# A change to a kernel

A Trainium2 kernel in Tile for eight cores. Each change is traced through the code before it is run; then its result is given, and at the end why.

## The inputs

From the reference program:

~~~python
D_MODEL = 1024
BATCH = 1
SEQ = 1024
DEPTH = 1
DEC_BATCH = 1
DEC_SEQ = 1024
PAST_LEN = 128
HEAD_DIM = 64
HEADS_PER_GROUP = 4
ATTN_PATTERNS = ((128, 1), (512, 4), (2048, 16))
N_ATTN_HEADS = HEADS_PER_GROUP * len(ATTN_PATTERNS)
ATTN_WIDTH = N_ATTN_HEADS * HEAD_DIM
ATTN_OUT_WIDTH = HEADS_PER_GROUP * HEAD_DIM
ROPE_DIM = HEAD_DIM // 4
ROPE_THETA = 500000.0
POOL_WINDOWS = (2, 4, 8, 16)
POOL_WIDTH = D_MODEL // 2
POOL_GROUP = POOL_WIDTH // len(POOL_WINDOWS)
IN_WIDTH = POOL_WIDTH + 3 * ATTN_WIDTH
D_FF = -(-8 * D_MODEL // (3 * 256)) * 256
BLOCK_Q = 64
NORM_EPS = 1e-6
kernel_name = "gated_pool_dilated_attn_encoder"
_drawn_inputs = setup_float32
def setup_float32(seed: int = 0) -> dict:
    key = jax.random.key(0)
    ks = jax.random.split(key, 18)
    f32 = jnp.float32
    def dense(k, shape, fan_in):
        return jax.random.normal(k, shape, f32) * (fan_in ** -0.5)
    def gain(k, shape):
        return 1.0 + 0.05 * jax.random.normal(k, shape, f32)
    return {
        "x_prompt": jax.random.normal(ks[0], (BATCH, SEQ, D_MODEL), f32),
        "x_sample": jax.random.normal(ks[1], (DEC_BATCH, DEC_SEQ, D_MODEL), f32),
        "norm_mix": gain(ks[2], (DEPTH, D_MODEL)),
        "w_in": dense(ks[3], (DEPTH, D_MODEL, IN_WIDTH), D_MODEL),
        "pool_maps": dense(ks[4], (DEPTH, len(POOL_WINDOWS), POOL_GROUP, POOL_GROUP), POOL_GROUP),
        "pool_scale": gain(ks[5], (DEPTH, POOL_WIDTH)),
        "w_up_pool": dense(ks[6], (DEPTH, POOL_WIDTH, D_MODEL), POOL_WIDTH),
        "w_up_attn": dense(ks[7], (DEPTH, ATTN_OUT_WIDTH, D_MODEL), ATTN_OUT_WIDTH),
        "w_gate": dense(ks[8], (DEPTH, D_MODEL, 2 * D_MODEL), D_MODEL),
        "b_gate": 0.02 * jax.random.normal(ks[9], (DEPTH, 2 * D_MODEL), f32),
        "w_out": dense(ks[10], (DEPTH, D_MODEL, D_MODEL), D_MODEL),
        "norm_ffn": gain(ks[11], (DEPTH, D_MODEL)),
        "w_ffn_gate": dense(ks[12], (DEPTH, D_MODEL, D_FF), D_MODEL),
        "w_ffn_up": dense(ks[13], (DEPTH, D_MODEL, D_FF), D_MODEL),
        "w_ffn_down": dense(ks[14], (DEPTH, D_FF, D_MODEL), D_FF),
        "norm_final": gain(ks[15], (D_MODEL,)),
    }
def setup_float32(seed=0):
    import zlib
    import numpy as np
    out = dict(_drawn_inputs(seed))
    spreads = {}
    factors = {'b_gate': 8.0}
    for name, (base, spread) in spreads.items():
        noise = np.random.default_rng([zlib.crc32(name.encode()), seed]).standard_normal(out[name].shape)
        drawn = base * np.exp(spread * noise) if base else spread * noise
        out[name] = __import__('jax').numpy.asarray(drawn.astype(out[name].dtype))
    for name, factor in factors.items():
        out[name] = (out[name] * factor).astype(out[name].dtype)
    return out
def setup_inputs():
    return {k: jnp.asarray(v).astype(jnp.bfloat16) for k, v in setup_float32(0).items()}
~~~

## The kernel

This version passes the check below.

~~~python
import numpy as np
import ml_dtypes
import concourse.bass as bass
from concourse import mybir
from concourse.kernels.custom_comms.mesh import (
    tile_mesh_allgather_device,
    tile_mesh_alltoall_device,
)
BF = mybir.dt.bfloat16
F32 = mybir.dt.float32
ACT = mybir.ActivationFunctionType
ALU = mybir.AluOpType
GROUPS = [list(range(8))]
EPS = 1e-6
NEG = -1e30
def input_shard_spec():
    return {}
def _tables():
    half = 8
    inv = (500000.0 ** (-np.arange(half, dtype=np.float32) / half)).astype(np.float32)
    ang = np.arange(1024, dtype=np.float32)[:, None] * inv[None, :]
    cos, sin = np.cos(ang).T, np.sin(ang).T
    c = np.ones((128, 1024), np.float32)
    s = np.zeros((128, 1024), np.float32)
    rot = np.zeros((128, 128), np.float32)
    for b in (0, 64):
        c[b : b + 8] = cos
        c[b + 8 : b + 16] = cos
        s[b : b + 8] = sin
        s[b + 8 : b + 16] = sin
        for e in range(8):
            rot[b + e + 8, b + e] = -1.0
            rot[b + e, b + e + 8] = 1.0
    q = np.arange(128)[:, None]
    k = np.arange(256)[None, :]
    mid = np.where((k >= q) & (k <= q + 128), 0.0, NEG)
    first = np.where(np.abs(k - q) <= 64, 0.0, NEG)
    last = np.where(np.abs(k - 128 - q) <= 64, 0.0, NEG)
    k2 = np.arange(128)[None, :]
    m2 = np.where((q % 2) == (k2 % 2), 0.0, NEG)
    ident = np.eye(128)
    pos = np.arange(1024)
    icnt = np.zeros((4, 1024), np.float32)
    for i, w in enumerate((2, 4, 8, 16)):
        lo = np.clip(pos - w // 2, 0, 1024)
        hi = np.clip(pos + w // 2, 0, 1024)
        icnt[i] = 1.0 / (hi - lo).astype(np.float32)
    bf = ml_dtypes.bfloat16
    return (
        ident.astype(bf),
        np.concatenate([rot, mid, first, last, m2], axis=1).astype(bf),
        np.concatenate([c, s], axis=1).astype(bf),
        icnt,
    )
def kernel(tc, ins, outs):
    nc = tc.nc
    pid = nc.partition_id()
    E = mybir.EngineType
    with tc.manual_schedule(engines={E.PE, E.SP, E.Activation, E.DVE}):
        _body(tc, nc, pid, ins, outs)
def _body(tc, nc, pid, ins, outs):
    hh = pid & 3
    seq = pid >> 2
    idn_np, pack_np, cs_np, icnt_np = _tables()
    idn_d = nc.inline_tensor(idn_np)
    pack_d = nc.inline_tensor(pack_np)
    cs_d = nc.inline_tensor(cs_np)
    icnt_d = nc.inline_tensor(icnt_np)
    w_in = ins["w_in"][0]
    xs_d = (ins["x_prompt"][0], ins["x_sample"][0])
    with (
        tc.sbuf_pool(name="const", bufs=1) as cp,
        tc.sbuf_pool(name="act", bufs=1) as ap,
        tc.sbuf_pool(name="work", bufs=2) as wp,
        tc.sbuf_pool(name="wring", bufs=1) as rp,
        tc.tile_pool(name="dram", bufs=1, space=bass.MemoryType.DRAM) as dp,
        tc.psum_pool(name="ps", bufs=1) as pp,
    ):
        def bank(tag, dt=F32, shape=(128, 512)):
            return pp.tile(list(shape), dt, name="ps" + tag, tag=tag, bufs=2)
        def wtile(nm):
            return rp.tile([128, 4096], BF, name=nm, tag="wring", bufs=7)
        e_ctx = tc.sbuf_pool(name="early", bufs=1)
        ep = e_ctx.__enter__()
        warm = cp.tile([128, 1], F32, name="warm")
        nc.vector.memset(warm[:], 0.0)
        x_seq = [ep.tile([128, 2, 1024], BF, name=f"x_seq{i}", tag=f"X{i}") for i in range(4)]
        def load_x(x):
            for i in range(4):
                nc.sync.dma_start(x_seq[i][:], x[256 * i : 256 * i + 256, :].rearrange("(t p) f -> p t f", p=128))
        with tc.If(seq < 1) as arm:
            load_x(xs_d[0])
        with arm.Else():
            load_x(xs_d[1])
        wqkv = ep.tile([128, 8, 9, 64], BF, name="wqkv", tag="W")
        wq_src = w_in[:, 512:2816].rearrange(
            "(kt p) (t g hd e) -> p kt t g (hd e)", p=128, t=3, g=3, hd=4
        )
        col = hh * 64
        def wq_load(eng, sl, t, g):
            eng.dma_start(wqkv[:, :, sl, :], wq_src[:, :, t, g, bass.ds(col, 64)])
        idn = cp.tile([128, 128], BF, name="idn")
        nc.scalar.dma_start(idn[:], idn_d[:, :])
        ident = idn[:, 0:128]
        vrow = cp.tile([32, 128], BF, name="vrow")
        nc.scalar.dma_start(vrow[0:8, :], ins["norm_mix"][0].rearrange("(m p) -> m p", p=128))
        for g in range(3):
            wq_load(nc.scalar, 6 + g, 2, g)
        nc.scalar.dma_start(vrow[8:16, :], ins["norm_ffn"][0].rearrange("(m p) -> m p", p=128))
        nc.scalar.dma_start(vrow[16:32, :], ins["b_gate"][0].rearrange("(m p) -> m p", p=128))
        nc.scalar.activation(warm[:], warm[:], ACT.Exp)
        wq_load(nc.sync, 2, 0, 2)
        wq_load(nc.sync, 3, 1, 2)
        pack = cp.tile([128, 1024], BF, name="pack")
        nc.sync.dma_start(pack[:], pack_d[:, :])
        rotm = pack[:, 0:128]
        m_mid, m_first, m_last = (pack[:, 128 + 256 * i : 384 + 256 * i] for i in range(3))
        m2 = pack[:, 896:1024]
        cs = ep.tile([128, 2048], BF, name="cs")
        nc.sync.dma_start(cs[:], cs_d[:, :])
        wq_load(nc.sync, 0, 0, 0)
        wq_load(nc.sync, 1, 0, 1)
        wq_load(nc.sync, 4, 1, 0)
        wq_load(nc.sync, 5, 1, 1)
        xo = ap.tile([128, 2, 1024], BF, name="xo")
        for a in range(2):
            nc.sync.dma_start(xo[:, a, :], xs_d[a][bass.ds(pid * 128, 128), :])
        wpool = ep.tile([128, 8, 128], BF, name="wpool")
        nc.sync.dma_start(
            wpool[:],
            w_in.rearrange("(kt p) c -> p kt c", p=128)[:, :, bass.ds(hh * 128, 128)],
        )
        icnt = ep.tile([128, 1024], F32, name="icnt")
        nc.sync.dma_start(icnt[:], icnt_d[bass.ds(hh, 1), :].partition_broadcast(128))
        pmap = ep.tile([128, 128], BF, name="pmap")
        nc.sync.dma_start(
            pmap[:],
            ins["pool_maps"][0].rearrange("g c d -> (g c) d")[bass.ds(hh * 128, 128), :],
        )
        pscale = cp.tile([128, 1], BF, name="pscale")
        nc.sync.dma_start(
            pscale[:], ins["pool_scale"].rearrange("o (c u) -> (o c) u", u=1)[bass.ds(hh * 128, 128), :]
        )
        wg_src = ins["w_gate"][0].rearrange("(kt p) c -> p kt c", p=128)
        wg, wo = [], []
        def load_wg(i):
            t = wtile("wg")
            nc.sync.dma_start(
                t[:].rearrange("p (kt c) -> p kt c", kt=8), wg_src[:, :, 512 * i : 512 * i + 512]
            )
            wg.append(t)
        wo_src = ins["w_out"][0].rearrange("(kt p) c -> p kt c", p=128)
        def load_wo(i):
            t = wtile("wo")
            nc.sync.dma_start(
                t[:].rearrange("p (kt c) -> p kt c", kt=8), wo_src[:, :, 512 * i : 512 * i + 512]
            )
            wo.append(t)
        wua = ap.tile([128, 2, 1024], BF, name="wua")
        gfin = cp.tile([128, 1024], BF, name="gfin")
        load_wg(0)
        load_wg(1)
        neghalf = cp.tile([128, 1], F32, name="neghalf")
        nc.gpsimd.memset(neghalf[:], -0.5)
        def rstd(ss_ap):
            v = wp.tile([128, 1], F32, name="rv", tag="rv", bufs=4)
            r = wp.tile([128, 1], F32, name="rr", tag="rr", bufs=4)
            nc.gpsimd.tensor_scalar(v[:], ss_ap, 1.0 / 1024, EPS, op0=ALU.mult, op1=ALU.add)
            nc.gpsimd.tensor_tensor(r[:], v[:], neghalf[:], op=ALU.pow)
            return r
        def sumsq(x_ap, dst):
            junk = wp.tile([128, 1024], BF, name="junk", tag="junk", bufs=2)
            nc.scalar.activation(junk[:, 0 : x_ap.shape[1]], x_ap, ACT.Square, accum_out=dst)
        def diag_of(r):
            d = wp.tile([128, 128], BF, name="diag", tag="diag", bufs=3)
            nc.vector.tensor_scalar(d[:], ident, r[:], None, op0=ALU.mult)
            return d
        def scaled_T(x_ap, d, gT, dst):
            for q in range(2):
                ps = bank("A", F32, (128, 4, 128))
                for kt in range(4):
                    c0 = 128 * (4 * q + kt)
                    nc.tensor.matmul(ps[:, kt, :], lhsT=x_ap[:, c0 : c0 + 128], rhs=d[:], start=True, stop=True)
                nc.vector.tensor_tensor(
                    dst[:, 4 * q : 4 * q + 4, :], ps[:],
                    gT[:, 4 * q : 4 * q + 4].unsqueeze(2).to_broadcast([128, 4, 128]), op=ALU.mult,
                )
        hT = ep.tile([128, 8, 1024], BF, name="hT")
        hO = ap.tile([128, 8, 256], BF, name="hO")
        vtok = ep.tile([128, 8, 3, 64], BF, name="vtok")
        vd = dp.tile([1024, 3, 64], BF, name="vd")
        ss_all = cp.tile([128, 12], F32, name="ss_all")
        gv = cp.tile([128, 32], F32, name="gv")
        gmT, gfT = gv[:, 0:8], gv[:, 8:16]
        bgh = gv[:, 16:32]
        q01 = ep.tile([128, 1024], BF, name="q01")
        k01 = ep.tile([128, 1024], BF, name="k01")
        q2 = ep.tile([64, 1024], BF, name="q2")
        k2 = ep.tile([64, 1024], BF, name="k2")
        def norm_start(i):
            src = x_seq[i // 2][:, i % 2, :] if i < 8 else xo[:, i - 8, :]
            sumsq(src, ss_all[:, i : i + 1])
            return src, diag_of(rstd(ss_all[:, i : i + 1]))
        def vproj(i):
            pv = bank("B")
            for kt in range(8):
                nc.tensor.matmul(
                    pv[:, 0:192], lhsT=hT[:, kt, i * 128 : i * 128 + 128], rhs=wqkv[:, kt, 6:9, :],
                    start=kt == 0, stop=kt == 7,
                )
            nc.scalar.copy(vtok[:, i], pv[:, 0:192].rearrange("p (g e) -> p g e", g=3))
        rope_pending = []
        def qk_mm(hf, c):
            s0 = (0, 4, 2)[c]
            sl = slice(512 * hf, 512 * hf + 512)
            ps = bank("M")
            for kt in range(8):
                nc.tensor.matmul(
                    ps[:], lhsT=wqkv[:, kt, s0 : s0 + 2, :].rearrange("p a e -> p (a e)"), rhs=hT[:, kt, sl],
                    start=kt == 0, stop=kt == 7,
                )
            qb = ep.tile([128, 512], BF, name="qb", tag="qb", bufs=2)
            nc.scalar.copy(qb[:], ps[:])
            rope_pending.append((hf, c, qb))
        def rope():
            hf, c, qb = rope_pending.pop(0)
            sl = slice(512 * hf, 512 * hf + 512)
            pr = bank("C")
            nc.tensor.matmul(pr[:], lhsT=rotm, rhs=qb[:], start=True, stop=True)
            t1 = ep.tile([128, 512], BF, name="t1", tag="t1", bufs=2)
            t2 = ep.tile([128, 512], BF, name="t2", tag="t2", bufs=2)
            nc.vector.tensor_tensor(t1[:], qb[:], cs[:, sl], op=ALU.mult)
            nc.vector.tensor_tensor(t2[:], pr[:], cs[:, 1024 + 512 * hf : 1536 + 512 * hf], op=ALU.mult)
            if c == 2:
                nc.vector.tensor_tensor(q2[:, sl], t1[0:64], t2[0:64], op=ALU.add)
                nc.vector.tensor_tensor(k2[:, sl], t1[64:128], t2[64:128], op=ALU.add)
            else:
                nc.vector.tensor_tensor((q01, k01)[c][:, sl], t1[:], t2[:], op=ALU.add)
        vflat = vd[:].rearrange("n g e -> n (g e)")
        def vstore(hf):
            nc.sync.dma_start(
                vflat[512 * hf : 512 * hf + 512, :].rearrange("(t p) c -> p t c", p=128),
                vtok[:, 4 * hf : 4 * hf + 4].rearrange("p t g e -> p t (g e)"),
            )
        ones = ep.tile([128, 512], BF, name="ones")
        nc.gpsimd.memset(ones[:], 1.0)
        st = [norm_start(0), norm_start(1)]
        gps = bank("B", BF, (128, 1024))
        nc.tensor.transpose(gps[:, 0:32], vrow[:], ident[0:32, 0:32])
        nc.vector.tensor_copy(gv[:, 0:16], gps[:, 0:16])
        nc.vector.tensor_scalar(bgh, gps[:, 16:32], 0.5, None, op0=ALU.mult)
        after = {
            5: [lambda: qk_mm(0, 2)],
            6: [rope, lambda: qk_mm(0, 0)],
            7: [rope, lambda: qk_mm(0, 1)],
        }
        for i in range(8):
            src, d = st.pop(0)
            scaled_T(src, d, gmT, hT[:, :, i * 128 : i * 128 + 128])
            st.append(norm_start(i + 2))
            if i > 0:
                vproj(i - 1)
            if i == 4:
                vstore(0)
                load_wg(2)
            for fn in after.get(i, ()):
                fn()
        vproj(7)
        vstore(1)
        v0 = ep.tile([128, 7, 64], BF, name="v0")
        nc.gpsimd.tensor_copy(v0[0:64], vtok[64:128, 0:7, 0, :])
        nc.gpsimd.tensor_copy(v0[64:128], vtok[0:64, 1:8, 0, :])
        v2 = ep.tile([128, 8, 64], BF, name="v2")
        nc.sync.dma_start(v2[:], vd[:, 2, :].rearrange("(i c) e -> i c e", c=8))
        v1 = ep.tile([128, 4, 2, 64], BF, name="v1")
        for b in range(2):
            nc.sync.dma_start(
                v1[:, :, b, :], vd[512 * b : 512 * b + 512, 1, :].rearrange("(p r) e -> p r e", r=4)
            )
        load_wg(3)
        wup = wtile("wup")
        nc.sync.dma_start(
            wup[:].rearrange("p (kt c) -> p kt c", kt=4),
            ins["w_up_pool"][0].rearrange("(kt p) c -> p kt c", p=128),
        )
        qk_mm(1, 2)
        rope()
        src, d = st.pop(0)
        scaled_T(src, d, gmT, hO[:, :, 0:128])
        qk_mm(1, 0)
        rope()
        src, d = st.pop(0)
        scaled_T(src, d, gmT, hO[:, :, 128:256])
        qk_mm(1, 1)
        u = ep.tile([128, 1024], F32, name="u", tag="X1")
        cum = ep.tile([128, 1048], F32, name="cum", tag="X0")
        nc.vector.memset(cum[:, 0:9], 0.0)
        pscale_f = cp.tile([128, 1], F32, name="pscale_f")
        nc.gpsimd.tensor_copy(pscale_f[:], pscale[:])
        def pool_mm(hf):
            ps = bank("M")
            for kt in range(8):
                nc.tensor.matmul(
                    ps[:], lhsT=wpool[:, kt, :], rhs=hT[:, kt, 512 * hf : 512 * hf + 512],
                    start=kt == 0, stop=kt == 7,
                )
            nc.scalar.copy(u[:, 512 * hf : 512 * hf + 512], ps[:])
        def pool_scan(hf):
            nc.vector.tensor_tensor_scan(
                cum[:, 9 + 512 * hf : 521 + 512 * hf], ones[:], u[:, 512 * hf : 512 * hf + 512],
                initial=0.0 if hf == 0 else cum[:, 520:521], op0=ALU.mult, op1=ALU.add,
            )
        pool_mm(0)
        rope()
        rope()
        pool_mm(1)
        pool_scan(0)
        pool_scan(1)
        nc.vector.tensor_copy(cum[:, 1033:1041], cum[:, 1032:1033].to_broadcast([128, 8]))
        w2 = nc.s_assert_within(
            ((hh & 1) + 1) * (((hh >> 1) * 3) + 1), 1, 8,
            skip_runtime_bounds_check_because="a power of two picked by two bits of the core index",
        )
        w2c = nc.s_assert_within(8 - w2, 0, 7, skip_runtime_bounds_check_because="w2 is 1 to 8")
        df = ep.tile([128, 1024], F32, name="df", tag="X2")
        pooled = ep.tile([128, 1024], BF, name="pooled")
        nc.vector.tensor_tensor(
            df[:], cum[:, bass.ds(w2 + 8, 1024)], cum[:, bass.ds(w2c, 1024)], op=ALU.subtract
        )
        nc.vector.tensor_tensor(df[:], df[:], icnt[:], op=ALU.mult)
        nc.vector.tensor_tensor(pooled[:], df[:], u[:], op=ALU.subtract)
        mixp = ep.tile([128, 8, 128], BF, name="mixp")
        def pool_map(hf):
            ps = bank("M")
            nc.tensor.matmul(ps[:], lhsT=pmap[:], rhs=pooled[:, 512 * hf : 512 * hf + 512], start=True, stop=True)
            nc.scalar.activation(
                mixp[:, 4 * hf : 4 * hf + 4, :].rearrange("p t c -> p (t c)"), ps[:], ACT.Copy, scale=pscale_f[:]
            )
        th = ap.tile([128, 16, 256], BF, name="th")
        ga = ap.tile([128, 8, 256], BF, name="ga")
        pmx = ap.tile([128, 8, 128], BF, name="pmx")
        def gate(m):
            wv = wg[m // 4][:].rearrange("p (kt c) -> p kt c", kt=8)
            ps = bank("M")
            for kt in range(8):
                nc.tensor.matmul(
                    ps[:, 0:256], lhsT=wv[:, kt, 128 * (m % 4) : 128 * (m % 4) + 128], rhs=hO[:, kt, :],
                    start=kt == 0, stop=kt == 7,
                )
            nc.scalar.activation(th[:, m, :], ps[:, 0:256], ACT.Tanh, bias=bgh[:, m : m + 1], scale=0.5)
        def a_up(m):
            wupv = wup[:].rearrange("p (kt c) -> p kt c", kt=4)
            pmv = pmx[:].rearrange("p (a g) t -> p g a t", a=2)
            ps = bank("M")
            for kt in range(4):
                nc.tensor.matmul(
                    ps[:, 0:256], lhsT=wupv[:, kt, 128 * m : 128 * m + 128], rhs=pmv[:, kt],
                    start=kt == 0, stop=kt == 3,
                )
            nc.vector.scalar_tensor_tensor(
                ga[:, m, :], th[:, m, :], 1.0, ps[:, 0:256], op0=ALU.add, op1=ALU.mult
            )
        og = [ep.tile([128, 8, 66], F32, name=f"og{g}") for g in range(3)]
        jobs = []
        q2v = q2[:].rearrange("e (i c) -> e c i", c=8)
        k2v = k2[:].rearrange("e (i c) -> e c i", c=8)
        for c in range(8):
            jobs.append((2, c, q2v[:, c], k2v[:, c], m2, [v2[:, c, :]]))
        q1v = q01[64:128, :].rearrange("e (j r) -> e r j", r=4)
        k1v = k01[64:128, :].rearrange("e (j r) -> e r j", r=4)
        for r in range(4):
            for b in range(2):
                jobs.append(
                    (1, r * 2 + b, q1v[:, r, 128 * b : 128 * b + 128], k1v[:, r, :], (m_first, m_last)[b],
                     [v1[:, r, 0, :], v1[:, r, 1, :]])
                )
        for i in range(8):
            q_ap = q01[0:64, 128 * i : 128 * i + 128]
            if i == 0:
                jobs.append((0, i, q_ap, k01[0:64, 0:256], m_first, [vtok[:, 0, 0, :], vtok[:, 1, 0, :]]))
            elif i == 7:
                jobs.append((0, i, q_ap, k01[0:64, 768:1024], m_last, [vtok[:, 6, 0, :], vtok[:, 7, 0, :]]))
            else:
                jobs.append(
                    (0, i, q_ap, k01[0:64, 128 * i - 64 : 128 * i + 192], m_mid, [v0[:, i - 1, :], v0[:, i, :]])
                )
        pes, pTs = {}, {}
        po_now = [None]
        def at_S(j):
            g, t, q_ap, k_ap, mask, _ = jobs[j]
            n = mask.shape[1]
            ps = bank("B")
            nc.tensor.matmul(ps[:, 0:n], lhsT=q_ap, rhs=k_ap, start=True, stop=True)
            sm = ep.tile([128, 256], F32, name="sm", tag="sm", bufs=3)
            nm = og[g][:, t, 65:66]
            nc.vector.tensor_tensor_reduce(
                sm[:, 0:n], ps[:, 0:n], mask, scale=-0.125, scalar=1e38, op0=ALU.add, op1=ALU.min, accum_out=nm
            )
            pe = ep.tile([128, 256], BF, name="pe", tag="pe", bufs=3)
            nc.scalar.activation(
                pe[:, 0:n], sm[:, 0:n], ACT.Exp, bias=nm, scale=-1.0, accum_out=og[g][:, t, 64:65]
            )
            pes[j] = pe
        def at_T(j):
            n = len(jobs[j][5])
            pe = pes.pop(j)
            tp = bank("A", BF, (128, 8, 128))
            for i in range(n):
                nc.tensor.transpose(tp[:, i, :], pe[:, 128 * i : 128 * i + 128], ident)
            pT = ep.tile([128, 2, 128], BF, name="pT", tag="pT", bufs=3)
            nc.vector.tensor_copy(pT[:, 0:n, :], tp[:, 0:n, :])
            pTs[j] = pT
        def at_AV(j):
            g, t, _, _, _, vs = jobs[j]
            pT = pTs.pop(j)
            if j % 4 == 0:
                po_now[0] = bank("C", F32, (128, 4, 64))
            po = po_now[0]
            for i, v in enumerate(vs):
                nc.tensor.matmul(po[:, j % 4, :], lhsT=pT[:, i, :], rhs=v, start=i == 0, stop=i == len(vs) - 1)
            if j % 4 == 3:
                nc.scalar.copy(og[g][:, t - 3 : t + 1, 0:64], po[:])
        scr = [None, dp.tile([1024, 66], F32, name="scr1"), dp.tile([1024, 66], F32, name="scr2")]
        tg = [og[0], ep.tile([128, 8, 66], F32, name="t1g"), ep.tile([128, 8, 66], F32, name="t2g")]
        def to_tokens(g):
            if g == 2:
                nc.sync.dma_start(scr[2][:].rearrange("(i c) e -> i c e", c=8), og[2][:])
            else:
                s1v = scr[1][:].rearrange("(b p r) e -> p r b e", b=2, r=4)
                o1v = og[1][:].rearrange("p (r b) e -> p r b e", b=2)
                for b in range(2):
                    nc.sync.dma_start(s1v[:, :, b, :], o1v[:, :, b, :])
            nc.sync.dma_start(tg[g][:], scr[g][:].rearrange("(t p) e -> p t e", p=128))
        m12 = ep.tile([128, 8, 66], F32, name="m12")
        def combine(eng, xs, out_nm, out_den, out_o, n, last):
            nc.vector.tensor_tensor(out_nm, xs[0][2], xs[1][2], op=ALU.min)
            w = wp.tile([128, 2, 8], F32, name="cw", tag="cw", bufs=2)
            for i in range(2):
                eng.tensor_tensor(w[:, i, 0:n], out_nm, xs[i][2], op=ALU.subtract)
            nc.scalar.activation(w[:, :, 0:n], w[:, :, 0:n], ACT.Exp)
            dd = wp.tile([128, 2, 8], F32, name="cd", tag="cd", bufs=2)
            for i in range(2):
                eng.tensor_tensor(dd[:, i, 0:n], w[:, i, 0:n], xs[i][1], op=ALU.mult)
            eng.tensor_tensor(out_den, dd[:, 0, 0:n], dd[:, 1, 0:n], op=ALU.add)
            if last:
                nc.vector.reciprocal(out_den, out_den)
                for i in range(2):
                    eng.tensor_tensor(w[:, i, 0:n], w[:, i, 0:n], out_den, op=ALU.mult)
            big = ep.tile([128, 2, 8, 64], F32, name="big", tag="big", bufs=2)
            for i in range(2):
                eng.tensor_tensor(
                    big[:, i, 0:n], xs[i][0], w[:, i, 0:n].unsqueeze(2).to_broadcast([128, n, 64]), op=ALU.mult
                )
            eng.tensor_tensor(out_o, big[:, 0, 0:n], big[:, 1, 0:n], op=ALU.add)
        def parts_of(t, lo, hi):
            return (t[:, lo:hi, 0:64], t[:, lo:hi, 64], t[:, lo:hi, 65])
        mrg = ep.tile([128, 8, 64], BF, name="mrg")
        fin = ep.tile([128, 2, 8], F32, name="fin")
        def pre_merge():
            combine(
                nc.gpsimd, [parts_of(tg[1], 0, 8), parts_of(tg[2], 0, 8)],
                m12[:, :, 65], m12[:, :, 64], m12[:, :, 0:64], 8, False,
            )
        def merge(hf):
            lo, hi = 4 * hf, 4 * hf + 4
            combine(
                nc.vector, [parts_of(tg[0], lo, hi), parts_of(m12, lo, hi)],
                fin[:, 0, lo:hi], fin[:, 1, lo:hi], mrg[:, lo:hi, :], 4, True,
            )
        gates = list(range(16))
        NJ = len(jobs)
        fill = {}
        for j in range(NJ + 3):
            if j < NJ:
                at_S(j)
            if 0 <= j - 2 < NJ:
                at_T(j - 2)
            if 0 <= j - 3 < NJ:
                at_AV(j - 3)
            if j == 10:
                nc.sync.dma_start(wua[:], ins["w_up_attn"][0].rearrange("(kt p) c -> p kt c", p=128))
                to_tokens(2)
                load_wo(0)
            if j == 18:
                to_tokens(1)
                load_wo(1)
                nc.sync.dma_start(gfin[:], ins["norm_final"][:].unsqueeze(0).partition_broadcast(128))
            if j == 7:
                pool_map(0)
            elif j == 8:
                pool_map(1)
                tile_mesh_alltoall_device(tc, pmx[:], mixp[:], replica_groups=GROUPS)
            elif j % 3 != 2 and len(gates) > 2:
                gate(gates.pop(0))
            if j == NJ:
                pre_merge()
        merge(0)
        merge(1)
        mrv = ap.tile([128, 8, 64], BF, name="mrv")
        tile_mesh_alltoall_device(tc, mrv[:], mrg[:], replica_groups=GROUPS)
        e_ctx.__exit__(None, None, None)
        l_ctx = tc.sbuf_pool(name="late", bufs=1, reuse_waits="tile")
        lp = l_ctx.__enter__()
        fg_src = ins["w_ffn_gate"][0].rearrange("(kt p) c -> p kt c", p=128)
        fu_src = ins["w_ffn_up"][0].rearrange("(kt p) c -> p kt c", p=128)
        fgu = []
        def load_fgu(j):
            t = wtile("fgu")
            tv = t[:].rearrange("p (u kt c) -> p u kt c", u=2, kt=8)
            nc.sync.dma_start(tv[:, 0], fg_src[:, :, 256 * j : 256 * j + 256])
            nc.sync.dma_start(tv[:, 1], fu_src[:, :, 256 * j : 256 * j + 256])
            fgu.append(tv)
        fd_src = ins["w_ffn_down"][0].rearrange("(ft p) c -> p ft c", p=128)
        fd = []
        load_fgu(0)
        load_fgu(1)
        for m in gates:
            gate(m)
        for m in range(8):
            a_up(m)
        mT = ap.tile([128, 2, 256], BF, name="mT")
        tp = bank("A", BF, (128, 8, 128))
        for a in range(2):
            for kt in range(2):
                nc.tensor.transpose(
                    tp[:, kt * 2 + a, :],
                    mrv[:, 4 * a + 2 * kt : 4 * a + 2 * kt + 2, :].rearrange("p s e -> p (s e)"),
                    ident,
                )
        nc.vector.tensor_copy(mT[:].rearrange("p k t -> p (k t)"), tp[:, 0:4, :].rearrange("p a t -> p (a t)"))
        for j in range(2, 11):
            load_fgu(j)
        for j in range(6):
            n = 4 if j < 5 else 2
            t = lp.tile([128, n, 1024], BF, name=f"fd{j}")
            nc.sync.dma_start(t[:], fd_src[:, 4 * j : 4 * j + n, :])
            fd.append(t)
        mixT = lp.tile([128, 8, 256], BF, name="mixT")
        for m in range(8):
            ps = bank("MC"[m % 2])
            for kt in range(2):
                nc.tensor.matmul(
                    ps[:, 0:256], lhsT=wua[:, kt, 128 * m : 128 * m + 128], rhs=mT[:, kt, :],
                    start=kt == 0, stop=kt == 1,
                )
            gb = wp.tile([128, 256], BF, name="gb", tag="gb", bufs=3)
            nc.vector.scalar_tensor_tensor(
                gb[:], th[:, 8 + m, :], 1.0, ps[:, 0:256], op0=ALU.add, op1=ALU.mult
            )
            nc.vector.tensor_tensor(mixT[:, m, :], gb[:], ga[:, m, :], op=ALU.add)
        x2 = lp.tile([128, 2, 1024], F32, name="x2")
        x2b = lp.tile([128, 2, 1024], BF, name="x2b")
        h2T = lp.tile([128, 8, 256], BF, name="h2T")
        sf = cp.tile([128, 2, 3], F32, name="sf")
        dg = []
        def w_out(a, hf, kts, ps):
            wv = wo[hf][:].rearrange("p (kt c) -> p kt c", kt=8)
            for kt in kts:
                nc.tensor.matmul(
                    ps[:], lhsT=mixT[:, kt, 128 * a : 128 * a + 128], rhs=wv[:, kt, :],
                    start=kt == 0, stop=kt == 7,
                )
        def resid(a, hf, ps):
            sl = slice(512 * hf, 512 * hf + 512)
            for dst in (x2b, x2):
                nc.vector.scalar_tensor_tensor(
                    dst[:, a, sl], ps[:], 0.5, xo[:, a, sl], op0=ALU.mult, op1=ALU.add
                )
            sumsq(x2b[:, a, sl], sf[:, a, hf : hf + 1])
        def norm2(a):
            nc.gpsimd.tensor_tensor(sf[:, a, 2:3], sf[:, a, 0:1], sf[:, a, 1:2], op=ALU.add)
            dg.append(diag_of(rstd(sf[:, a, 2:3])))
        for hf in range(2):
            ps = bank("MC"[hf])
            w_out(0, hf, range(8), ps)
            resid(0, hf, ps)
        norm2(0)
        ps = bank("M")
        w_out(1, 0, range(8), ps)
        resid(1, 0, ps)
        ps = bank("C")
        w_out(1, 1, range(4), ps)
        scaled_T(x2b[:, 0, :], dg[0], gfT, h2T[:, :, 0:128])
        w_out(1, 1, range(4, 8), ps)
        resid(1, 1, ps)
        norm2(1)
        actT = lp.tile([128, 22, 256], BF, name="actT")
        def ffn_block(f, t0, t1):
            n = t1 - t0
            tv = fgu[f // 2]
            cl = slice(128 * (f % 2), 128 * (f % 2) + 128)
            pg = bank("MC"[f % 2])
            for w in range(2):
                for kt in range(8):
                    nc.tensor.matmul(
                        pg[:, 256 * w : 256 * w + n], lhsT=tv[:, w, kt, cl], rhs=h2T[:, kt, t0:t1],
                        start=kt == 0, stop=kt == 7,
                    )
            sg = wp.tile([128, 256], BF, name="sg", tag="sg", bufs=3)
            nc.scalar.activation(sg[:, 0:n], pg[:, 0:n], ACT.Silu)
            nc.vector.tensor_tensor(actT[:, f, t0:t1], pg[:, 256 : 256 + n], sg[:, 0:n], op=ALU.mult)
        for f in range(4):
            if f == 3:
                scaled_T(x2b[:, 1, :], dg[1], gfT, h2T[:, :, 128:256])
            ffn_block(f, 0, 128)
        for f in range(4):
            ffn_block(f, 128, 256)
        for f in range(4, 22):
            ffn_block(f, 0, 256)
        for a in range(2):
            x3 = lp.tile([128, 1024], F32, name="x3", tag="x3", bufs=1)
            xg = lp.tile([128, 1024], F32, name="xg", tag="xg", bufs=1)
            y = wp.tile([128, 1024], BF, name="y", tag="y", bufs=2)
            s3 = wp.tile([128, 3], F32, name="s3", tag="s3", bufs=2)
            for hf in range(2):
                ps = bank("MC"[hf])
                for f in range(22):
                    nc.tensor.matmul(
                        ps[:], lhsT=actT[:, f, 128 * a : 128 * a + 128],
                        rhs=fd[f // 4][:, f % 4, 512 * hf : 512 * hf + 512],
                        start=f == 0, stop=f == 21,
                    )
                sl = slice(512 * hf, 512 * hf + 512)
                nc.vector.tensor_tensor(x3[:, sl], ps[:], x2[:, a, sl], op=ALU.add)
                sumsq(x3[:, sl], s3[:, hf : hf + 1])
                nc.gpsimd.tensor_tensor(xg[:, sl], x3[:, sl], gfin[:, sl], op=ALU.mult)
            nc.vector.tensor_tensor(s3[:, 2:3], s3[:, 0:1], s3[:, 1:2], op=ALU.add)
            r = rstd(s3[:, 2:3])
            nc.scalar.activation(y[:, 0:512], xg[:, 0:512], ACT.Copy, scale=r[:])
            nc.vector.tensor_scalar(y[:, 512:1024], xg[:, 512:1024], r[:], None, op0=ALU.mult)
            for hf in range(2):
                sl = slice(512 * hf, 512 * hf + 512)
                every = wtile("every")
                ev = every[:].rearrange("p (r f) -> p r f", r=8)
                tile_mesh_allgather_device(tc, ev, y[:, sl], "R p f -> S p R f", replica_groups=GROUPS)
                nc.sync.dma_start(
                    outs[a][0].rearrange("(r p) f -> p r f", p=128)[:, :, sl], ev,
                    cond=pid < 1, bounds_check="skip_entire_dma",
                )
        l_ctx.__exit__(None, None, None)
~~~

## The check

Each version is built for the chip and then run in the instruction-level simulator with its race detector on. The run must end, and the outputs must be finite and agree with the reference within bounds. A version can fail by a data race, a semaphore race, a deadlock, NaN or inf, wrong values, a read of memory that it has not written, or a refusal by the build. The simulator fills memory that was never written with NaN and refuses most reads of bytes that still belong to an earlier tile. Tile gives a tile its slot at its first write; tiles of one tag take their slots in the order in which the code first writes them, while other ready work may be reordered; a deadlock over slots is found when the kernel is built.

## Change 1, to the kernel above

~~~diff
--- before.py
+++ after.py
@@ -105,9 +105,9 @@
         vrow = cp.tile([32, 128], BF, name="vrow")
         nc.scalar.dma_start(vrow[0:8, :], ins["norm_mix"][0].rearrange("(m p) -> m p", p=128))
         for g in range(3):
-            wq_load(nc.scalar, 6 + g, 2, g)
-        nc.scalar.dma_start(vrow[8:16, :], ins["norm_ffn"][0].rearrange("(m p) -> m p", p=128))
-        nc.scalar.dma_start(vrow[16:32, :], ins["b_gate"][0].rearrange("(m p) -> m p", p=128))
+            wq_load(nc.gpsimd, 6 + g, 2, g)
+        nc.gpsimd.dma_start(vrow[8:16, :], ins["norm_ffn"][0].rearrange("(m p) -> m p", p=128))
+        nc.gpsimd.dma_start(vrow[16:32, :], ins["b_gate"][0].rearrange("(m p) -> m p", p=128))
         nc.scalar.activation(warm[:], warm[:], ACT.Exp)
         wq_load(nc.sync, 2, 0, 2)
         wq_load(nc.sync, 3, 1, 2)
@@ -283,6 +283,10 @@
             wup[:].rearrange("p (kt c) -> p kt c", kt=4),
             ins["w_up_pool"][0].rearrange("(kt p) c -> p kt c", p=128),
         )
+        nc.sync.dma_start(wua[:], ins["w_up_attn"][0].rearrange("(kt p) c -> p kt c", p=128))
+        load_wo(0)
+        load_wo(1)
+        nc.sync.dma_start(gfin[:], ins["norm_final"][:].unsqueeze(0).partition_broadcast(128))
         qk_mm(1, 2)
         rope()
         src, d = st.pop(0)
@@ -314,9 +318,6 @@
         rope()
         rope()
         pool_mm(1)
-        pool_scan(0)
-        pool_scan(1)
-        nc.vector.tensor_copy(cum[:, 1033:1041], cum[:, 1032:1033].to_broadcast([128, 8]))
         w2 = nc.s_assert_within(
             ((hh & 1) + 1) * (((hh >> 1) * 3) + 1), 1, 8,
             skip_runtime_bounds_check_because="a power of two picked by two bits of the core index",
@@ -324,11 +325,20 @@
         w2c = nc.s_assert_within(8 - w2, 0, 7, skip_runtime_bounds_check_because="w2 is 1 to 8")
         df = ep.tile([128, 1024], F32, name="df", tag="X2")
         pooled = ep.tile([128, 1024], BF, name="pooled")
-        nc.vector.tensor_tensor(
-            df[:], cum[:, bass.ds(w2 + 8, 1024)], cum[:, bass.ds(w2c, 1024)], op=ALU.subtract
-        )
-        nc.vector.tensor_tensor(df[:], df[:], icnt[:], op=ALU.mult)
-        nc.vector.tensor_tensor(pooled[:], df[:], u[:], op=ALU.subtract)
+        def pool_tail():
+            nc.vector.tensor_copy(cum[:, 1033:1041], cum[:, 1032:1033].to_broadcast([128, 8]))
+        def pool_diff(hf):
+            sl = slice(512 * hf, 512 * hf + 512)
+            nc.vector.tensor_tensor(
+                df[:, sl], cum[:, bass.ds(w2 + (8 + 512 * hf), 512)], cum[:, bass.ds(w2c + 512 * hf, 512)],
+                op=ALU.subtract,
+            )
+        def pool_mean(hf):
+            sl = slice(512 * hf, 512 * hf + 512)
+            nc.vector.tensor_tensor(df[:, sl], df[:, sl], icnt[:, sl], op=ALU.mult)
+        def pool_sub(hf):
+            sl = slice(512 * hf, 512 * hf + 512)
+            nc.vector.tensor_tensor(pooled[:, sl], df[:, sl], u[:, sl], op=ALU.subtract)
         mixp = ep.tile([128, 8, 128], BF, name="mixp")
         def pool_map(hf):
             ps = bank("M")
@@ -351,7 +361,7 @@
         def a_up(m):
             wupv = wup[:].rearrange("p (kt c) -> p kt c", kt=4)
             pmv = pmx[:].rearrange("p (a g) t -> p g a t", a=2)
-            ps = bank("M")
+            ps = bank("MC"[m % 2])
             for kt in range(4):
                 nc.tensor.matmul(
                     ps[:, 0:256], lhsT=wupv[:, kt, 128 * m : 128 * m + 128], rhs=pmv[:, kt],
@@ -432,44 +442,76 @@
                     nc.sync.dma_start(s1v[:, :, b, :], o1v[:, :, b, :])
             nc.sync.dma_start(tg[g][:], scr[g][:].rearrange("(t p) e -> p t e", p=128))
         m12 = ep.tile([128, 8, 66], F32, name="m12")
-        def combine(eng, xs, out_nm, out_den, out_o, n, last):
-            nc.vector.tensor_tensor(out_nm, xs[0][2], xs[1][2], op=ALU.min)
-            w = wp.tile([128, 2, 8], F32, name="cw", tag="cw", bufs=2)
-            for i in range(2):
-                eng.tensor_tensor(w[:, i, 0:n], out_nm, xs[i][2], op=ALU.subtract)
-            nc.scalar.activation(w[:, :, 0:n], w[:, :, 0:n], ACT.Exp)
-            dd = wp.tile([128, 2, 8], F32, name="cd", tag="cd", bufs=2)
-            for i in range(2):
-                eng.tensor_tensor(dd[:, i, 0:n], w[:, i, 0:n], xs[i][1], op=ALU.mult)
-            eng.tensor_tensor(out_den, dd[:, 0, 0:n], dd[:, 1, 0:n], op=ALU.add)
-            if last:
-                nc.vector.reciprocal(out_den, out_den)
+        def combine(xs, out_nm, out_den, out_o, n, last):
+            V = nc.vector
+            w = wp.tile([128, 2, 8], F32, name="cw", tag="cw", bufs=3)
+            dd = wp.tile([128, 2, 8], F32, name="cd", tag="cd", bufs=3)
+            big = ep.tile([128, 2, 8, 64], F32, name="big", tag="big", bufs=2)
+            def weights():
+                V.tensor_tensor(out_nm, xs[0][2], xs[1][2], op=ALU.min)
                 for i in range(2):
-                    eng.tensor_tensor(w[:, i, 0:n], w[:, i, 0:n], out_den, op=ALU.mult)
-            big = ep.tile([128, 2, 8, 64], F32, name="big", tag="big", bufs=2)
-            for i in range(2):
-                eng.tensor_tensor(
+                    V.tensor_tensor(w[:, i, 0:n], out_nm, xs[i][2], op=ALU.subtract)
+                nc.scalar.activation(w[:, :, 0:n], w[:, :, 0:n], ACT.Exp)
+            def den():
+                for i in range(2):
+                    V.tensor_tensor(dd[:, i, 0:n], w[:, i, 0:n], xs[i][1], op=ALU.mult)
+                V.tensor_tensor(out_den, dd[:, 0, 0:n], dd[:, 1, 0:n], op=ALU.add)
+                if last:
+                    V.reciprocal(out_den, out_den)
+                    for i in range(2):
+                        V.tensor_tensor(w[:, i, 0:n], w[:, i, 0:n], out_den, op=ALU.mult)
+            def scale(i):
+                V.tensor_tensor(
                     big[:, i, 0:n], xs[i][0], w[:, i, 0:n].unsqueeze(2).to_broadcast([128, n, 64]), op=ALU.mult
                 )
-            eng.tensor_tensor(out_o, big[:, 0, 0:n], big[:, 1, 0:n], op=ALU.add)
+            def add():
+                V.tensor_tensor(out_o, big[:, 0, 0:n], big[:, 1, 0:n], op=ALU.add)
+            return [weights, den, lambda: scale(0), lambda: scale(1), add]
         def parts_of(t, lo, hi):
             return (t[:, lo:hi, 0:64], t[:, lo:hi, 64], t[:, lo:hi, 65])
         mrg = ep.tile([128, 8, 64], BF, name="mrg")
         fin = ep.tile([128, 2, 8], F32, name="fin")
         def pre_merge():
-            combine(
-                nc.gpsimd, [parts_of(tg[1], 0, 8), parts_of(tg[2], 0, 8)],
+            return combine(
+                [parts_of(tg[1], 0, 8), parts_of(tg[2], 0, 8)],
                 m12[:, :, 65], m12[:, :, 64], m12[:, :, 0:64], 8, False,
             )
         def merge(hf):
             lo, hi = 4 * hf, 4 * hf + 4
-            combine(
-                nc.vector, [parts_of(tg[0], lo, hi), parts_of(m12, lo, hi)],
+            return combine(
+                [parts_of(tg[0], lo, hi), parts_of(m12, lo, hi)],
                 fin[:, 0, lo:hi], fin[:, 1, lo:hi], mrg[:, lo:hi, :], 4, True,
             )
+        fg_src = ins["w_ffn_gate"][0].rearrange("(kt p) c -> p kt c", p=128)
+        fu_src = ins["w_ffn_up"][0].rearrange("(kt p) c -> p kt c", p=128)
+        fgu = []
+        def load_fgu(j):
+            t = wtile("fgu")
+            tv = t[:].rearrange("p (u kt c) -> p u kt c", u=2, kt=8)
+            first = nc.sync.dma_start(tv[:, 0], fg_src[:, :, 256 * j : 256 * j + 256])
+            nc.sync.dma_start(tv[:, 1], fu_src[:, :, 256 * j : 256 * j + 256])
+            fgu.append(tv)
+            return first
+        def a2a_pool():
+            tile_mesh_alltoall_device(tc, pmx[:], mixp[:], replica_groups=GROUPS)
+        NJ = len(jobs)
+        side = {
+            1: [lambda: pool_scan(0)],
+            2: [lambda: pool_scan(1)],
+            3: [pool_tail, lambda: pool_diff(0)],
+            4: [lambda: pool_mean(0)],
+            5: [lambda: pool_sub(0)],
+            6: [lambda: pool_diff(1)],
+            7: [lambda: pool_mean(1)],
+            8: [lambda: pool_sub(1)],
+            9: [lambda: pool_map(0), lambda: pool_map(1), a2a_pool],
+            10: [lambda: to_tokens(2), lambda: load_fgu(0)],
+            18: [lambda: to_tokens(1), lambda: load_fgu(1)],
+        }
+        pm = pre_merge()
+        for k in range(5):
+            side[23 + k] = [pm[k]]
         gates = list(range(16))
-        NJ = len(jobs)
-        fill = {}
         for j in range(NJ + 3):
             if j < NJ:
                 at_S(j)
@@ -477,45 +519,25 @@
                 at_T(j - 2)
             if 0 <= j - 3 < NJ:
                 at_AV(j - 3)
-            if j == 10:
-                nc.sync.dma_start(wua[:], ins["w_up_attn"][0].rearrange("(kt p) c -> p kt c", p=128))
-                to_tokens(2)
-                load_wo(0)
-            if j == 18:
-                to_tokens(1)
-                load_wo(1)
-                nc.sync.dma_start(gfin[:], ins["norm_final"][:].unsqueeze(0).partition_broadcast(128))
-            if j == 7:
-                pool_map(0)
-            elif j == 8:
-                pool_map(1)
-                tile_mesh_alltoall_device(tc, pmx[:], mixp[:], replica_groups=GROUPS)
-            elif j % 3 != 2 and len(gates) > 2:
+            if j != 9 and j % 2 == 0 and len(gates) > 2 or j % 6 == 1:
                 gate(gates.pop(0))
-            if j == NJ:
-                pre_merge()
-        merge(0)
-        merge(1)
+            for fn in side.get(j, ()):
+                fn()
+            if j == NJ + 2:
+                m0, m1 = merge(0), merge(1)
+                for fn in m0:
+                    fn()
+        while gates:
+            gate(gates.pop(0))
+        for fn in m1:
+            fn()
         mrv = ap.tile([128, 8, 64], BF, name="mrv")
         tile_mesh_alltoall_device(tc, mrv[:], mrg[:], replica_groups=GROUPS)
         e_ctx.__exit__(None, None, None)
         l_ctx = tc.sbuf_pool(name="late", bufs=1, reuse_waits="tile")
         lp = l_ctx.__enter__()
-        fg_src = ins["w_ffn_gate"][0].rearrange("(kt p) c -> p kt c", p=128)
-        fu_src = ins["w_ffn_up"][0].rearrange("(kt p) c -> p kt c", p=128)
-        fgu = []
-        def load_fgu(j):
-            t = wtile("fgu")
-            tv = t[:].rearrange("p (u kt c) -> p u kt c", u=2, kt=8)
-            nc.sync.dma_start(tv[:, 0], fg_src[:, :, 256 * j : 256 * j + 256])
-            nc.sync.dma_start(tv[:, 1], fu_src[:, :, 256 * j : 256 * j + 256])
-            fgu.append(tv)
         fd_src = ins["w_ffn_down"][0].rearrange("(ft p) c -> p ft c", p=128)
         fd = []
-        load_fgu(0)
-        load_fgu(1)
-        for m in gates:
-            gate(m)
         for m in range(8):
             a_up(m)
         mT = ap.tile([128, 2, 256], BF, name="mT")
@@ -527,9 +549,15 @@
                     mrv[:, 4 * a + 2 * kt : 4 * a + 2 * kt + 2, :].rearrange("p s e -> p (s e)"),
                     ident,
                 )
-        nc.vector.tensor_copy(mT[:].rearrange("p k t -> p (k t)"), tp[:, 0:4, :].rearrange("p a t -> p (a t)"))
+        mT_copy = nc.vector.tensor_copy(mT[:].rearrange("p k t -> p (k t)"), tp[:, 0:4, :].rearrange("p a t -> p (a t)"))
         for j in range(2, 11):
-            load_fgu(j)
+            first = load_fgu(j)
+            if j == 2:
+                tc.add_manual_dep(
+                    first.ins, mT_copy.ins.name,
+                    mybir.DependencyInfo(mybir.DependencyClass.Sync, mybir.DependencyReason.DATA),
+                    reason="the exchange goes first on the DMA engines",
+                )
         for j in range(6):
             n = 4 if j < 5 else 2
             t = lp.tile([128, n, 1024], BF, name=f"fd{j}")
~~~

### Trace

1. The hunks in order:
   - Three `wq_load` calls and two `vrow` loads move from the ACT queue to the gpsimd queue.
   - `wua`, `wo` 0 and 1 (tag `wring`, 7 slots) and `gfin` are loaded after `wup` on SP.
   - The pool scans and differences become closures split into halves of 512 (`cum`, `df`, `pooled`, `icnt`).
   - `a_up` alternates PSUM tags M and C.
   - `combine` returns five closures and runs entirely on DVE (`cw` and `cd` bufs 3, `big` bufs 2).
   - `load_fgu` moves up and returns its first DMA.
   - A `side` table schedules closures by `j`, the gate condition changes, and the merges are placed at the end.
   - A manual dependency ties the `fgu` 2 load to `mT_copy`.

2. gpsimd loads. `wq_load(nc.gpsimd, 6 + g, 2, g)` is a plain bf16 to bf16 copy between HBM and SBUF, which the Trainium skill's page on DMA allows from GpSimd. Each load has 128 x 8 runs of 128 bytes, so 64 data descriptors per engine on each side and about 195 for all three with completions, a modest number. The writes to `vrow` go to partitions 0-7, 8-15 and 16-31, which are disjoint. The single reader, `nc.tensor.transpose(gps[:, 0:32], vrow[:], ...)`, covers all three, so its tracked dependencies reach every writer. No fault follows here.

3. `wring` order. First writes now run wg0, wg1, wg2 (at `i == 4`), wg3, wup, wo0, wo1: seven tiles in seven slots, so the early `load_wo` calls need no release. The eighth is fgu0 at j = 10, taking wg0's slot, last read by `gate(3)`. Is `gate(3)` emitted before then? The gate condition gives j=0: 0, j=1: 1, j=2: 2, j=4: 3, j=6: 4, j=7: 5, j=8: 6, j=10: 7. Gate 3 comes at j = 4 and gates 4-7, the readers of wg1, are out by j = 10, before fgu1 at j = 18. Both releases precede their waiters in program order.

4. Can `gates.pop(0)` meet an empty list, since `or j % 6 == 1` has no length test? Continuing: j=12: 8, 13: 9, 14: 10, 16: 11, 18: 12, 19: 13, leaving two. At j = 20, 22 and 24 the length test stops a pop. j = 25 pops gate 14, leaving one, and j = 26 pops nothing. `while gates` emits gate 15. All sixteen run once, before the loads of fgu2 and fgu3 need wg2 and wg3.

5. Later `wring` slots: fgu4 takes wup after `a_up`, and fgu5 and fgu6 take wo0 and wo1. SP blocks there until `w_out` has read them. `w_out` needs mixT, made from `wua`, `mT`, `th` and `ga`, all loaded or computed without any later SP load. No cycle closes.

6. Pool halves. `pool_scan(0)` at j=1 writes cum 9..520, `pool_scan(1)` at j=2 writes 521..1032, and `pool_tail` at j=3 writes 1033..1040. `pool_diff(0)` at w2 = 8 reads 16..527, after both scans. `pool_diff(1)` reads at most from 8 + 520 = 528 through 1039, inside the tail, and its lower operand reaches at most 7 + 512 + 511 = 1030. Elements 0..8 come from the memset. The half windows match the whole ones, and `pool_map` at j = 9 follows `pool_sub(1)` at j = 8.

7. PSUM. `a_up` uses M and C after the last `at_AV` (j = 26) has copied `po` out, so no open accumulation holds a C slot. Four tags at two banks are still eight banks.

8. `to_tokens(2)` at j = 10 needs group 2, jobs 0-7. Job 7's AV and copy occur at j = 10, ahead of the `side` functions. `to_tokens(1)` at j = 18 likewise follows job 15's AV. Both are in order.

9. Does every closure of `pre_merge` run? `jobs` has 8 entries for `c`, 4 x 2 for `r` and `b`, and 8 for `i`, so `NJ` = 24. The table is filled by `for k in range(5): side[23 + k] = [pm[k]]`, giving keys 23, 24, 25, 26 and 27. The loop is `for j in range(NJ + 3)`, that is 0..26. By number: j=23 `weights`, j=24 `den`, j=25 `scale(0)`, j=26 `scale(1)`. Key 27 holds `add` and is never looked up.

10. Does another line run `add` for that list? After the loop come `while gates` and `for fn in m1`. `m0` and `m1` are the lists from `merge(0)` and `merge(1)`, and nothing iterates `pm` again. So `V.tensor_tensor(out_o, big[:, 0, 0:n], big[:, 1, 0:n], op=ALU.add)` with `out_o` = `m12[:, :, 0:64]` is not emitted.

11. What of `m12` gets written? `weights` writes `m12[:, :, 65]` and `den` writes `m12[:, :, 64]`. These give the tile its slot, but columns 0..63 of every row have no writer. The merge takes `parts_of(m12, lo, hi)`, whose first element is `t[:, lo:hi, 0:64]`, and its `scale(1)` multiplies `xs[1][0]`, those 64 columns, by the weight. That is a read of unwritten bytes on every core, at j = 26 for half 0 (`m0`) and after the gates for half 1. No synchronization supplies the missing write. The fill is NaN, so it would pass through `big`, `mrg`, the exchange and both outputs.

12. Remaining places. The manual dependency makes an SP load wait for a DVE copy already emitted before it. `mT_copy` needs the second exchange, whose inner lines are not printed; no printed line has it need fgu2. The `cw`, `cd` and `big` tiles of `pm`, `m0` and `m1` are first written in code order. `pm`'s `big` is written twice and not read, and `m1`'s takes its slot afterwards. Nothing earlier than step 11 fails.

13. Weighing: the only fault found is certain on every schedule and every core. The table's last key, 27, is one past the loop's last j, 26, so `m12[:, :, 0:64]` is read without ever having been written. NaN in the outputs would be the consequence, but the unwritten read comes first. The forecast is a failure by a read of memory never written.

Verdict before the run: it reads memory that it has not written, or goes out of bounds (chance of passing: 3 in 100).

### Result

The version read memory that it had not written, or went out of bounds.

~~~text
concourse.bass_interp.WorkerFailure: Worker process crashed during simulation: 1 (exit code 1), 2 (exit code 1), 3 (exit code 1), 4 (exit code 1), 5 (exit code 1), 6 (exit code 1), 7 (exit code 1), 8 (exit code 1)
Worker 1 raised RuntimeError: Attempt to read data for sbuf tensor m12_658 (id: 116) accessed memory that's uninitialized
(The other workers' errors are in this exception's `raised`, and on stderr.)
~~~

## Trying a fix

Steps 9 to 11 found this fault. The message names `m12_658`, the tile `m12`, on worker 1 and lists workers 1 to 8 as crashed: key 27 of `side` lies past j = 26, so `add` never writes columns 0..63. A repair can emit all five closures before `m0` within j = 26; starting at 22 does so.

~~~diff
--- before.py
+++ after.py
@@ -511,5 +511,5 @@
         pm = pre_merge()
         for k in range(5):
-            side[23 + k] = [pm[k]]
+            side[22 + k] = [pm[k]]
         gates = list(range(16))
         for j in range(NJ + 3):
~~~

The keys become 22 to 26, so `add` fills `m12[:, :, 0:64]` at j = 26 before `m0` reads it, and no other key is past the loop. `weights` at 22 still follows `to_tokens(1)` at 18. The tiles of `cw`, `cd` and `big` keep their order, and `add` is the last use of the first `big`. What remains is a fault behind the first one, in the second exchange or at the manual dependency on `mT_copy`. Chance of passing: 88 in 100.

The patched version passed the check.

The pass confirms that all five closures of `pre_merge()` are now emitted, and shows no second fault behind the first; the patched version was not run on a chip. The patch cures the fault and adds no manual dependency; the addition that it brings back is ordered by the dependencies that Tile tracks. It gives up only the chosen places: each closure stands one job earlier. Filing the last two closures together under key 26 would also do by the code, but no run tested that.

## Why change 1 failed

The rule is the check's: SBUF bytes must be written before a `tensor_tensor` reads them, as `scale(1)` does here. Filing a closure in `side` emits nothing; only a key that the loop looks up does. Before the change `combine` issued its last addition as a plain call at `j == NJ`, ahead of both merges. By the code a chip would be harmed too: it would merge whatever those bytes held (not run).

The trace in hindsight. The forecast was right, and steps 9 to 11 decided it. Step 1 is wrong in two details on which nothing turns: `combine` keeps its `Exp` on `nc.scalar`, so it does not run entirely on DVE, and `pool_scan` was already a function over halves of 512 before the change. Step 5's "No cycle closes" and step 12's remark on `mT_copy` rested partly on the exchange, whose inner lines are not printed; the patched version passed with the lines around it unchanged, which settles them for the build and simulator. The same pass agrees with the gate count of step 4 and the half windows of step 6.

To carry over. When straight-line code is cut into closures filed in a table by loop index, compare the largest key with the loop's last index, and check that the closure making the final write is emitted before its first reader.
